# A change to a kernel

A Trainium2 kernel in raw Bass for eight cores. Each change is traced through the code before it is run; then its result is given, and at the end why.

## The inputs

From the reference program:

~~~python
D_MODEL = 1024
BATCH = 1
SEQ = 512
DEPTH = 1
MEM_LEN = 256
MEM_HEADS = 4
MEM_HEAD_DIM = D_MODEL // 8
RET_HEADS = 4
RET_QK_DIM = D_MODEL // 8
RET_V_DIM = D_MODEL // 4
RET_CHUNK = 128
ROPE_BASE = 10000.0
POOL_WINDOWS = (2, 4, 8, 16)
POOL_GROUP = D_MODEL // 8
POOL_WIDTH = POOL_GROUP * len(POOL_WINDOWS)
FFN_HIDDEN = 4 * D_MODEL
N_BRANCHES = 3
EPS = 1e-6
RET_QK_W = RET_HEADS * RET_QK_DIM
RET_V_W = RET_HEADS * RET_V_DIM
MEM_Q_W = MEM_HEADS * MEM_HEAD_DIM
COL_SIZES = (RET_QK_W, RET_QK_W, RET_V_W, RET_V_W, POOL_WIDTH, MEM_Q_W, N_BRANCHES * D_MODEL)
COL_SPLITS = tuple(int(s) for s in np.cumsum(COL_SIZES)[:-1])
IN_PROJ_W = int(sum(COL_SIZES))
kernel_name = "hybrid_retention_pool_memory_encoder"
_drawn_inputs = setup_inputs
def setup_inputs(seed: int = 0) -> dict:
    key = jax.random.key(seed)
    ks = jax.random.split(key, 20)
    f32 = jnp.float32
    def dense(k, shape, fan_in):
        return jax.random.normal(k, shape, f32) * (fan_in ** -0.5)
    base = 1.0 - 2.0 ** (-5.0 - jnp.arange(RET_HEADS, dtype=f32))
    base_logit = jnp.log(base) - jnp.log1p(-base)
    decay_logit = base_logit[None, None, :] + 0.05 * jax.random.normal(ks[3], (DEPTH, 2, RET_HEADS), f32)
    return {
        "x": jax.random.normal(ks[0], (BATCH, SEQ, D_MODEL), f32),
        "mem": jax.random.normal(ks[1], (BATCH, MEM_LEN, D_MODEL), f32),
        "w_in": dense(ks[2], (DEPTH, D_MODEL, IN_PROJ_W), D_MODEL),
        "ret_decay_logit": decay_logit,
        "w_ret_o": dense(ks[4], (DEPTH, RET_V_W, D_MODEL), RET_V_W),
        "w_pool_grp": dense(ks[5], (DEPTH, len(POOL_WINDOWS), POOL_GROUP, POOL_GROUP), POOL_GROUP),
        "pool_scale": 1.0 + 0.1 * jax.random.normal(ks[6], (DEPTH, POOL_WIDTH), f32),
        "w_pool_o": dense(ks[7], (DEPTH, POOL_WIDTH, D_MODEL), POOL_WIDTH),
        "w_mem_kv": dense(ks[8], (DEPTH, D_MODEL, 2 * MEM_Q_W), D_MODEL),
        "w_mem_o": dense(ks[9], (DEPTH, MEM_Q_W, D_MODEL), MEM_Q_W),
        "w_out": dense(ks[10], (DEPTH, D_MODEL, D_MODEL), D_MODEL),
        "w_ff1": dense(ks[11], (DEPTH, D_MODEL, FFN_HIDDEN), D_MODEL),
        "w_ff2": dense(ks[12], (DEPTH, FFN_HIDDEN, D_MODEL), FFN_HIDDEN),
        "norm1_g": 1.0 + 0.05 * jax.random.normal(ks[13], (DEPTH, D_MODEL), f32),
        "norm2_g": 1.0 + 0.05 * jax.random.normal(ks[14], (DEPTH, D_MODEL), f32),
        "mem_norm_g": 1.0 + 0.05 * jax.random.normal(ks[15], (D_MODEL,), f32),
        "final_norm_g": 1.0 + 0.05 * jax.random.normal(ks[16], (D_MODEL,), f32),
    }
def setup_inputs(seed=0):
    import zlib
    import numpy as np
    out = dict(_drawn_inputs(seed))
    spreads = {}
    factors = {'mem_norm_g': 8.0, 'pool_scale': 4.135, 'norm2_g': 3.112}
    for name, (base, spread) in spreads.items():
        noise = np.random.default_rng([zlib.crc32(name.encode()), seed]).standard_normal(out[name].shape)
        drawn = base * np.exp(spread * noise) if base else spread * noise
        out[name] = __import__('jax').numpy.asarray(drawn.astype(out[name].dtype))
    for name, factor in factors.items():
        out[name] = (out[name] * factor).astype(out[name].dtype)
    return out
~~~

## The kernel

This version passes the check below. Parts that the changes do not touch are left out, as marked.

~~~python
from contextlib import ExitStack
import numpy as np
import concourse.bass as bass
from concourse import mybir
FP32 = mybir.dt.float32
FP32R = mybir.dt.float32r
ALU = mybir.AluOpType
ACT = mybir.ActivationFunctionType
AX = mybir.AxisListType
CORES = 8
P = 128
D = 1024
S = 512
TOK = S // CORES
KD = D // P
TT = S // P
M = 256
MT = M // P
HEADS = 4
VD = 256
HALF = D // 2
POOL_WINDOWS = (2, 4, 8, 16)
HALO = max(POOL_WINDOWS) // 2
NEAR = TOK + 2 * HALO
OWN = slice(HALO, HALO + TOK)
HIDDEN = 4 * D
FF_GROUPS = HIDDEN // D
EPS = 1e-6
QK_SCALE = float(P) ** -0.5
BLOCK = 2048
RING = 10
CHUNKS = 3
KB = 1024
SBUF_BASE, SBUF_END = 16512, 229344
STAGES, BLOCKS = {}, 0
for _name, _count in (("k", 2), ("qm", 4), ("gate_r", 4), ("gate_p", 4), ("mk", 2), ("pool", 2), ("gate_m", 4),
                      ("g", 4), ("v", 4), ("o_pool", 2), ("mv", 2), ("o_ret", 4), ("o_mem", 2), ("out", 4),
                      ("ff1_0", 4), ("ff1_1", 4), ("ff1_2", 4), ("ff1_3", 4), ("ff2", 16)):
    STAGES[_name] = (BLOCKS, _count)
    BLOCKS += _count
BANK_USES = ([f"xt{t}{c}" for t in range(TT) for c in range(2)] + [f"k{i}" for i in range(HEADS)]
             + ["qm", "gate_r", "qmT"] + [f"mt{t}{c}" for t in range(MT) for c in range(2)] + ["gate_p"]
             + [f"mk{i}" for i in range(HEADS)] + ["sT0", "sT1", "pool", "ms", "gate_m", "g"]
             + [f"G{q}" for q in range(4)] + ["eT", "mix", "vx", "vy", "yT"] + [f"am{q}" for q in range(4)]
             + ["o_pool", "retT", "ax", "ay", "o_ret", "attT", "o_mem0", "o_mem1", "mrgT0", "out0", "mrgT1", "out1", "x1T0",
                "x1T1"]
             + ["ff1_0", "norm2", "ff1_1", "hidT0", "gain_f", "ff1_2", "hidT1", "ff1_3", "hidT2", "ff2", "hidT3",
                "norm_f"])
BANK_OF = {name: (n % 8, n // 8) for n, name in enumerate(BANK_USES)}
KEY_STAGES = ("k", "mk")
BY_BLOCKS = {"vx": "v", "vy": "v", "ax": "mv", "ay": "mv", "o_mem1": "o_mem", "out1": "out"}
KEY_BLOCKS = [n for stage in KEY_STAGES for n in range(STAGES[stage][0], sum(STAGES[stage]))]
def used_count(n):
    return n + 1 - sum(b <= n for b in KEY_BLOCKS)
def encoder_kernel(nc, x_rot, x_half, mem, stream, params, ident_d, cos_d, sin_d, dist_d, band_d, pair_d,
                   grp_d, gain_rows_d, sel_d, out):
    ctx = ExitStack()
    with ctx:
        top = [SBUF_BASE]
        def at(name, offset, width, dtype=FP32, parts=P):
            assert offset + 4 * width <= SBUF_END, name
            return nc.alloc_sbuf_tensor_at(name, [parts, width], dtype, offset=offset)
        def sb(name, width, dtype=FP32, parts=P):
            offset = -(-top[0] // 32) * 32
            top[0] = offset + 4 * width
            return at(name, offset, width, dtype, parts)
        def region(kb):
            here = [top[0]]
            top[0] += kb * KB
            end = top[0]
            def placed(name, width, dtype=FP32, parts=P):
                offset, here[0] = here[0], here[0] + 4 * width
                assert here[0] <= end, name
                return at(name, offset, width, dtype, parts)
            def again():
                here[0] = end - kb * KB
            return placed, again
        def sem(name):
            return ctx.enter_context(nc.semaphore(name))
        def tiles(t, width):
            return t[:, :].rearrange("p (k s) -> p k s", s=width)
        def r32(ap):
            return ap.bitcast(FP32)
        ring = [sb(f"ring{s}", BLOCK) for s in range(RING)]
        placed, again = region(16)
# ... lines 86 to 88 left out
        memT_hi, memT_lo = tiles(mr_hi, M), tiles(mr_lo, M)
        mem_hi, mem_lo = tiles(mr_hi, D), tiles(mr_lo, D)
        placed, again = region(32)
# ... lines 92 to 100 left out
        placed, again = region(8)
        mem_nat = tiles(placed("mem_nat", MT * D), D)
        again()
        amT = tiles(placed("amT", KD * 256), 256)
        placed, again = region(8)
        kT = tiles(placed("kT", HEADS * S), S)
        again()
        GT = tiles(placed("GT", KD * 256), 256)
        wk_hi, wk_lo = sb("wk_hi", CHUNKS * S, FP32R), sb("wk_lo", CHUNKS * S, FP32R)
        sT_hi, sT_lo = wk_hi[:, 0:2 * S], wk_lo[:, 0:2 * S]
        aT_hi, aT_lo = wk_hi[:, 2 * S:3 * S], wk_lo[:, 2 * S:3 * S]
        placed, again = region(26)
        cos, sin = placed("cos", S), placed("sin", S)
        dist, far, near = (placed(n, TT * TOK) for n in ("dist", "far", "near"))
        swapped = [placed(f"swapped{b}", S) for b in range(2)]
        k_cos, k_sin = placed("k_cos", S), [placed(f"k_sin{b}", S) for b in range(2)]
        mem_squares = placed("mem_squares", D)[:, :]
        qm_nat = placed("qm_nat", S)
        q_swap, q_cos, q_sin = (placed(n, HEADS * TOK) for n in ("q_swap", "q_cos", "q_sin"))
        again()
        pool_nat, expo, scores = placed("pool_nat", S), placed("expo", S), placed("scores", 2 * S)
        mixT, swish, o_nat, att_nat = placed("mixT", 256), placed("swish", S), placed("o_nat", S), placed("att_nat", 256)
        gain_rows, sel = placed("gain_rows", S, parts=2), placed("sel", P, parts=2)
        mkT = tiles(sb("mkT", HEADS * M), M)
        placed, again = region(4)
        junk = placed("square_junk", D)
        again()
        decay = placed("decay", TT * HEADS * TOK)
        hN = tiles(sb("h_near", KD * NEAR), NEAR)
        qT, mqT = sb("qT", HEADS * TOK), sb("mqT", HEADS * TOK)
# ... lines 131 to 134 left out
        g1, g_mem, g2 = (par[:, KD * j:KD * (j + 1)] for j in range(3))
# ... lines 136 to 140 left out
        row_max, row_sum, row_inv = tiny("row_max", 2), tiny("row_sum", 2), tiny("row_inv", 2)
# ... lines 142 to 145 left out
        bank = [ctx.enter_context(nc.psum_tensor(f"bank{b}", [P, S], FP32)) for b in range(8)]
        raw_in = [sem(f"raw_in{s}") for s in range(RING)]
        rows_in = [sem(f"rows_in{s}") for s in range(TT + MT)]
        params_in, ident_in, rope_in, dist_in = sem("params_in"), sem("ident_in"), sem("rope_in"), sem("dist_in")
        late_in, stored = sem("late_in"), sem("stored")
        tail_in, final_in = sem("tail_in"), sem("final_in")
        block_used, keys_done, mem_keys_done = sem("block_used"), sem("keys_done"), sem("mem_keys_done")
        chunk_rounded, chunks_split, chunk_used = sem("chunk_rounded"), sem("chunks_split"), sem("chunk_used")
        turned_rounded, rows_rounded, rows_split = sem("turned_rounded"), sem("rows_rounded"), sem("rows_split")
        scores_set, scores_rounded, rope_set = sem("scores_set"), sem("scores_rounded"), sem("rope_set")
        bank_full = [sem(f"bank_full{b}") for b in range(8)]
        bank_free = [sem(f"bank_free{b}") for b in range(8)]
        consts_set = sem("consts_set")
        squares_summed, msq_set, rms_set, normed = (sem(n) for n in ("squares_summed", "msq_set", "rms_set", "normed"))
        hT_ready, near_ready, memT_ready = sem("hT_ready"), sem("near_ready"), sem("memT_ready")
        logit_abs, logit_exp, log_decay_set, decay_set = (sem(n) for n in ("logit_abs", "logit_exp", "log_decay_set",
                                                                           "decay_set"))
        halves_swapped, sin_done, kT_ready = sem("halves_swapped"), sem("sin_done"), sem("kT_ready")
        qm_copied, q_swapped, q_sin_done, qT_ready = (sem(n) for n in ("qm_copied", "q_swapped", "q_sin_done",
                                                                       "qT_ready"))
        mkT_ready, sT_ready, GT_ready = sem("mkT_ready"), sem("sT_ready"), sem("GT_ready")
        max_set, expo_set, aT_ready, amT_ready = sem("max_set"), sem("expo_set"), sem("aT_ready"), sem("amT_ready")
        expo_rounded = sem("expo_rounded")
        pool_copied, mixT_ready, yT_ready = sem("pool_copied"), sem("mixT_ready"), sem("yT_ready")
        sig_set = sem("sig_set")
        var_set, rstd_set, o_ready, retT_ready = sem("var_set"), sem("rstd_set"), sem("o_ready"), sem("retT_ready")
        att_ready, attT_ready = sem("att_ready"), sem("attT_ready")
# ... lines 173 to 178 left out
        def psum(name):
            return bank[BANK_OF[name][0]]
        def free_sem(name):
            return bank_free[BANK_OF[name][0]]
        def full(name):
            stage = BY_BLOCKS.get(name, name)
            if stage in STAGES:
                first, count = STAGES[stage]
                return block_used, used_count(first + count - 1)
            if name[0] == "k":
                return keys_done, int(name[1]) + 1
            if name[:2] == "mk":
                return mem_keys_done, int(name[2]) + 1
            b = BANK_OF[name][0]
            counted = [u for u in BANK_USES if BANK_OF[u][0] == b and u not in STAGES and u not in BY_BLOCKS
                       and u[0] != "k" and u[:2] != "mk"]
            return bank_full[b], counted.index(name) + 1
        def by_gain(gain, k0, k1, width):
            return gain[:, k0:k1].unsqueeze(2).broadcast_to([P, k1 - k0, width])
        block = ctx.enter_context(nc.Block())
        @block.sync
        def _(sp):
            def load_blocks(stage):
                first, count = STAGES[stage]
                for n in range(first, first + count):
                    if n >= RING:
# ... lines 205 to 207 left out
                        else:
                            sp.wait_ge(block_used, used_count(old))
                    whole = D if n == BLOCKS - 1 else BLOCK
                    sp.dma_start(ring[n % RING][:, 0:whole], stream[n][:, 0:whole]).then_inc(raw_in[n % RING], 16)
# ... lines 212 to 223 left out
            for t in range(MT):
                sp.dma_start(mem_nat[:, t, :], mem[t * P:(t + 1) * P, :]).then_inc(rows_in[TT + t], 16)
            for dst, src in ((band[0:NEAR, :], band_d), (grp[:, :], grp_d), (pair[:, :], pair_d)):
                sp.dma_start(dst, src).then_inc(late_in, 16)
            for stage in list(STAGES)[2:]:
                if stage == "out":
                    sp.wait_ge(GT_ready, 4)
                    for dst, src in ((xh[:, :], x_half), (gain_rows[:, :], gain_rows_d), (sel[:, :], sel_d)):
                        sp.dma_start(dst, src).then_inc(final_in, 16)
# ... lines 233 to 238 left out
        LATE, FINAL = 3 * 16, 3 * 16
        def chunk_free(q):
            if q % KD == KD - 1:
                return keys_done, HEADS
            return chunk_used, q + 1 - q // KD
        @block.tensor
        def _(pe):
            def open_bank(name):
                b, uses = BANK_OF[name]
                if uses:
                    pe.wait_ge(bank_free[b], uses)
            def block_in(n):
                pe.wait_ge(raw_in[n % RING], 16 * (n // RING + 1))
                return ring[n % RING]
            def project(stage, lhs, blocks=None):
                first, count = STAGES[stage]
                dst = psum(stage)
                for b in range(count) if blocks is None else blocks:
                    if b == 0:
                        open_bank(stage)
                    w = block_in(first + b)
                    for kk in range(2):
                        k = 2 * b + kk
                        if first + b == BLOCKS - 1 and kk:
                            pe.wait_ge(tail_in, 16)
                        for half in range(2):
                            c = kk * D + half * HALF
                            last = pe.matmul(dst[half * TOK:(half + 1) * TOK, :], lhs(k), w[:, c:c + HALF],
                                             start=k == 0, stop=k == 2 * count - 1)
                    last.then_inc(block_used, 1)
# ... lines 269 to 285 left out
            def transpose_halves(name, src, first, tiles):
                open_bank(name)
                for c in range(tiles):
                    cols = slice((first + c) * P, (first + c + 1) * P)
                    last = pe.transpose(psum(name)[:, c * P:(c + 1) * P], src[:, cols], ident[:, :])
                last.then_inc(full(name)[0], 1)
            def halves_of(tile):
                return lambda j: tile[:, j * TOK:(j + 1) * TOK]
            def own(k):
                return hN[:, k, OWN]
            def three(dst, wh, wl, xh, xl, first, last):
                pe.matmul(dst, wh, xh, start=first, stop=False)
                pe.matmul(dst, wh, xl, start=False, stop=False)
                return pe.matmul(dst, wl, xh, start=False, stop=last)
            def keys(stage, x_hi, x_lo, width, done):
                for i in range(HEADS):
                    open_bank(f"{stage}{i}")
                for k in range(KD):
                    q = KEY_STAGES.index(stage) * KD + k
                    pe.wait_ge(chunks_split, q + 1)
                    for i in range(HEADS):
                        c = (q % CHUNKS) * S + i * P
                        last = three(psum(f"{stage}{i}")[:, 0:width], wk_hi[:, c:c + P], wk_lo[:, c:c + P],
                                     x_hi[:, k, :], x_lo[:, k, :], k == 0, k == KD - 1)
                        if k == KD - 1:
                            last.then_inc(done, 1)
                    if k < KD - 1:
                        last.then_inc(chunk_used, 1)
            def values(stage, uses, lhs, width):
# ... lines 315 to 318 left out
                for b in range(count):
                    w = block_in(first + b)
                    for kk in range(per):
                        k = b * per + kk
                        for i, half in ((0, 0), (0, 1), (1, 0), (1, 1)):
                            head = 2 * half + i
                            c = kk * HEADS * width + head * width
                            last = pe.matmul(psum(uses[i])[half * TOK:(half + 1) * TOK, 0:width], lhs(k, head),
                                             w[:, c:c + width], start=k == 0, stop=k == KD - 1)
                    last.then_inc(block_used, 1)
            def turn_rows(kind, t, rows, s):
                pe.wait_ge(normed, s + 1)
                for c in range(2):
                    name = f"{kind}{t}{c}"
                    open_bank(name)
                    for j in range(4):
                        f = (4 * c + j) * P
                        last = pe.transpose(psum(name)[:, j * P:(j + 1) * P], rows[:, t, f:f + P], ident[:, :])
                    last.then_inc(full(name)[0], 1)
# ... lines 338 to 344 left out
            project("gate_r", own)
            pe.wait_ge(qm_copied, 1)
            transpose_halves("qmT", qm_nat, 0, 4)
            for t in range(MT):
                turn_rows("mt", t, mem_nat, TT + t)
            project("gate_p", own)
            pe.wait_ge(memT_ready, 2 * MT)
            keys("mk", memT_hi, memT_lo, M, mem_keys_done)
            pe.wait_ge(kT_ready, HEADS)
            pe.wait_ge(qT_ready, 1)
            for jj in range(2):
                name = f"sT{jj}"
                open_bank(name)
                for j in (2 * jj, 2 * jj + 1):
                    for i in range(HEADS):
                        c = (j % 2) * 256 + i * TOK
                        last = pe.matmul(psum(name)[:, c:c + TOK], kT[:, i, j * P:(j + 1) * P],
                                         qT[:, i * TOK:(i + 1) * TOK], start=True, stop=True)
                last.then_inc(full(name)[0], 1)
            first, count = STAGES["pool"]
            open_bank("pool")
            for b in range(count):
                w = block_in(first + b)
                for kk in range(4):
                    k = 4 * b + kk
                    last = pe.matmul(psum("pool")[0:NEAR, :], hN[:, k, :], w[:, kk * S:(kk + 1) * S],
                                     start=k == 0, stop=k == KD - 1)
                last.then_inc(block_used, 1)
            pe.wait_ge(mkT_ready, HEADS)
            open_bank("ms")
            for i in range(2):
                for half in range(2):
                    head = 2 * half + i
                    last = pe.matmul(psum("ms")[half * TOK:(half + 1) * TOK, i * M:(i + 1) * M],
                                     mqT[:, head * TOK:(head + 1) * TOK], mkT[:, head, :], start=True, stop=True)
            last.then_inc(full("ms")[0], 1)
            project("gate_m", own)
            project("g", own)
            pe.wait_ge(rows_split, TT)
            pe.wait_ge(sT_ready, 2)
            for q in range(4):
                name = f"G{q}"
# ... lines 387 to 392 left out
                last.then_inc(full(name)[0], 1)
            pe.wait_ge(expo_set, 2)
            open_bank("eT")
            for mt in range(MT):
# ... lines 397 to 400 left out
            last.then_inc(full("eT")[0], 1)
            pe.wait_ge(pool_copied, 1)
            pe.wait_ge(late_in, LATE)
            open_bank("mix")
# ... lines 405 to 407 left out
            last.then_inc(full("mix")[0], 1)
            pe.wait_ge(GT_ready, 4)
            values("v", ("vx", "vy"), lambda k, head: GT[:, k, head * TOK:(head + 1) * TOK], VD)
            pe.wait_ge(mixT_ready, 1)
# ... lines 412 to 415 left out
            last.then_inc(full("yT")[0], 1)
            pe.wait_ge(rows_split, TT + MT)
            pe.wait_ge(aT_ready, 1)
            for q in range(4):
# ... lines 420 to 431 left out
            pe.wait_ge(amT_ready, 4)
            def am_head(k, head):
                c = (head % 2) * P + (head // 2) * TOK
                return amT[:, k, c:c + TOK]
# ... lines 436 to 442 left out
            def att_head(head):
                return attT[:, (head % 2) * P + (head // 2) * TOK:(head % 2) * P + (head // 2 + 1) * TOK]
            for part in range(2):
                project_part("o_mem", att_head, part)
            def turn_merged(part):
                pe.wait_ge(merged, part + 1)
                transpose_halves(f"mrgT{part}", sig["r"], 2 * part, 2)
# ... lines 450 to 467 left out
            def turn_hidden(g):
                pe.wait_ge(relu_set, g + 1)
                transpose_halves(f"hidT{g}", relu[g % 2], 0, 4)
# ... lines 471 to 483 left out
            def hidden(k):
                return halves_of(hidT[k // KD])(k % KD)
# ... lines 486 to 497 left out
        def _(act):
            def square_rows(s, rows):
                act.wait_ge(rows_in[s], 16)
                if s:
                    act.wait_ge(squares_summed, s)
                act.activation(junk[:, :], rows, ACT.Square, accum_out=ssq[:, s:s + 1]).then_inc(squares_summed, 1)
            def sigmoid(dst, name):
                act.wait_ge(*full(name))
                act.activation(dst[:, :], psum(name)[:, :], ACT.Sigmoid).then_inc(sig_set, 1)
            def round_turned(name, dst):
                act.wait_ge(*full(name))
                act.activation(dst, psum(name)[:, :].rearrange("p (k n) -> p k n", n=P), ACT.Copy)\
                    .then_inc(turned_rounded, 1)
            def round_x(t):
                for c in range(2):
                    round_turned(f"xt{t}{c}", hT_hi[:, 4 * c:4 * c + 4, t * P:(t + 1) * P])
            def round_chunk(q, gain):
                n, k = KEY_BLOCKS[q // 4], q % KD
                act.wait_ge(raw_in[n % RING], 16 * (n // RING + 1))
                if q >= CHUNKS:
                    act.wait_ge(*chunk_free(q - CHUNKS))
                act.activation(wk_hi[:, (q % CHUNKS) * S:(q % CHUNKS + 1) * S],
                               ring[n % RING][:, (q % 4) * S:(q % 4 + 1) * S], ACT.Copy, scale=gain[:, k:k + 1])\
                    .then_inc(chunk_rounded, 1)
            def round_rows(s, dst, src):
                act.wait_ge(normed, s + 1)
                act.activation(dst, src, ACT.Copy).then_inc(rows_rounded, 1)
            for t in range(TT):
                square_rows(t, x_nat[:, t, :])
# ... lines 527 to 539 left out
            act.wait_ge(rope_in, 32)
            act.activation(cos[half:P, :], cos[0:half, :], ACT.Copy).then_inc(rope_set, 1)
            act.activation(sin[0:half, :], sin[half:P, :], ACT.Copy, scale=-1.0).then_inc(rope_set, 1)
            for q in range(6, KD):
                round_chunk(q, g1)
            act.wait_ge(log_decay_set, 1)
            act.activation(decay[:, :], decay[:, :], ACT.Exp).then_inc(decay_set, 1)
            for i in range(HEADS):
# ... lines 548 to 551 left out
                act.activation(dst[0:half, :], src[half:P, :], ACT.Copy)
                act.activation(dst[half:P, :], src[0:half, :], ACT.Copy).then_inc(halves_swapped, 1)
            act.wait_ge(keys_done, HEADS)
            act.wait_ge(near_ready, 1)
            for t in range(TT):
                round_rows(t, row_hi[:, t, :], x_nat[:, t, :])
            act.wait_ge(*full("qm"))
            act.activation(qm_nat[:, :], psum("qm")[:, :], ACT.Copy).then_inc(qm_copied, 1)
            act.wait_ge(qm_copied, 1)
            act.sem_inc(free_sem("qm"), 1)
# ... lines 562 to 567 left out
            act.activation(mqT[:, :].rearrange("p (h n) -> p h n", n=TOK), turned[:, :, 1, :], ACT.Copy)\
                .then_inc(q_swapped, 1)
            act.wait_ge(rows_split, TT)
            for t in range(MT):
                for c in range(2):
                    round_turned(f"mt{t}{c}", memT_hi[:, 4 * c:4 * c + 4, t * P:(t + 1) * P])
            for q in range(KD, KD + CHUNKS):
                round_chunk(q, g_mem)
            sigmoid(sig["p"], "gate_p")
            for q in range(KD + CHUNKS, 2 * KD):
                round_chunk(q, g_mem)
            for i in range(HEADS):
                act.wait_ge(*full(f"mk{i}"))
                act.activation(mkT[:, i, :], psum(f"mk{i}")[:, 0:M], ACT.Copy).then_inc(mkT_ready, 1)
            for t in range(MT):
                round_rows(TT + t, mem_hi[:, t, :], mem_nat[:, t, :])
            for jj in range(2):
                act.wait_ge(scores_set, jj + 1)
                act.activation(sT_hi[:, jj * S:(jj + 1) * S], scores[:, jj * S:(jj + 1) * S], ACT.Copy)\
                    .then_inc(scores_rounded, 1)
            act.wait_ge(*full("pool"))
            act.activation(pool_nat[0:NEAR, :], psum("pool")[0:NEAR, :], ACT.Copy).then_inc(pool_copied, 1)
            act.wait_ge(max_set, 1)
            for i in range(2):
                act.activation(expo[:, i * M:(i + 1) * M], psum("ms")[:, i * M:(i + 1) * M], ACT.Exp,
                               bias=row_max[:, i:i + 1], scale=QK_SCALE,
                               accum_out=row_sum[:, i:i + 1]).then_inc(expo_set, 1)
            sigmoid(sig["m"], "gate_m")
            sigmoid(swish, "g")
            act.wait_ge(*full("eT"))
            act.activation(aT_hi, psum("eT")[:, :], ACT.Copy).then_inc(expo_rounded, 1)
            act.wait_ge(*full("mix"))
            act.activation(mixT[:, :], psum("mix")[:, 0:4 * TOK], ACT.Copy).then_inc(mixT_ready, 1)
            act.wait_ge(*full("retT"))
            act.activation(retT[:, :], psum("retT")[:, :], ACT.Copy).then_inc(retT_ready, 1)
            act.wait_ge(*full("attT"))
            act.activation(attT[:, :], psum("attT")[:, 0:256], ACT.Copy).then_inc(attT_ready, 1)
            for c in range(2):
                act.wait_ge(*full(f"mrgT{c}"))
# ... lines 607 to 610 left out
            def square_hidden(g):
                act.wait_ge(*full(f"hidT{g}"))
                act.activation(hidT[g][:, :], psum(f"hidT{g}")[:, :], ACT.Square).then_inc(hidT_ready, 1)
            square_hidden(0)
            act.wait_ge(*full("gain_f"))
            act.activation(gain_f[:, :], psum("gain_f")[:, :], ACT.Copy).then_inc(gain_set, 1)
            for g in range(1, FF_GROUPS):
                square_hidden(g)
# ... lines 619 to 626 left out
            act.wait_ge(x2_squared, 2)
            act.activation(y[:, HALF // 2:], x2g[:, HALF // 2:], ACT.Copy, scale=rms_f[:, 0:1]).then_inc(y_ready[1], 1)
        @block.vector
        def _(dve):
            steps = [0]
            def link(ins):
                ins.then_inc(vec_step, 1)
                steps[0] += 1
                dve.wait_ge(vec_step, steps[0])
            def mean_square(s):
                if s < TT:
                    dve.wait_ge(squares_summed, s + 1)
                dve.tensor_scalar(msq[:, s:s + 1], ssq[:, s:s + 1], 1.0 / D, EPS, ALU.mult, ALU.add)\
                    .then_inc(msq_set, 1)
            def norm_rows(s, rows):
                dve.wait_ge(rms_set, s + 1)
                dve.tensor_scalar(rows, rows, rms[:, s:s + 1], None, ALU.mult).then_inc(normed, 1)
            def gained(name, dst, gain, k0, k1, width):
                dve.wait_ge(*full(name))
                return dve.tensor_tensor(dst, psum(name)[:, 0:(k1 - k0) * width]
                                         .rearrange("p (k n) -> p k n", n=width),
                                         by_gain(gain, k0, k1, width), ALU.mult)
            def rest_of_turned(name, count, dst, hi):
                dve.wait_ge(turned_rounded, count)
                return dve.tensor_tensor(dst, psum(name)[:, :].rearrange("p (k n) -> p k n", n=P), r32(hi),
                                         ALU.subtract)
            def rest_of_x(t):
                for c in range(2):
                    name = f"xt{t}{c}"
                    tile = (slice(None), slice(4 * c, 4 * c + 4), slice(t * P, (t + 1) * P))
                    rest_of_turned(name, 2 * t + c + 1, hT_lo[tile], hT_hi[tile]).then_inc(free_sem(name), 1)
            def rest_of_chunk(q, gain):
                n, k, c = KEY_BLOCKS[q // 4], q % KD, slice((q % CHUNKS) * S, (q % CHUNKS + 1) * S)
                dve.wait_ge(chunk_rounded, q + 1)
                dve.scalar_tensor_tensor(out=wk_lo[:, c], in0=ring[n % RING][:, (q % 4) * S:(q % 4 + 1) * S],
                                         scalar=gain[:, k:k + 1], in1=r32(wk_hi[:, c]), op0=ALU.mult,
                                         op1=ALU.subtract).then_inc(chunks_split, 1)
            def rest_of_rows(s, dst, src, hi):
                dve.wait_ge(rows_rounded, s + 1)
                dve.tensor_tensor(dst, src, r32(hi), ALU.subtract).then_inc(rows_split, 1)
# ... lines 667 to 735 left out
            for t in range(TT):
                rest_of_rows(t, row_lo[:, t, :], x_nat[:, t, :], row_hi[:, t, :])
            dve.wait_ge(sig_set, 1)
            dve.sem_inc(free_sem("gate_r"), 1)
            dve.wait_ge(q_swapped, 1)
            turned = psum("qmT")[:, :].rearrange("p (h c n) -> p h c n", c=2, n=TOK)
            q_cos_h = q_cos[:, :].rearrange("p (h n) -> p h n", n=TOK)
# ... lines 743 to 751 left out
                        .then_inc(free_sem(f"mt{t}{c}"), 1)
            for t in range(MT):
                for c in range(2):
                    b, uses = BANK_OF[f"mt{t}{c}"]
                    dve.wait_ge(bank_free[b], uses + 1)
            dve.sem_inc(memT_ready, 2 * MT)
            for q in range(KD, 2 * KD):
                rest_of_chunk(q, g_mem)
            for t in range(MT):
                rest_of_rows(TT + t, mem_lo[:, t, :], mem_nat[:, t, :], mem_hi[:, t, :])
            dve.wait_ge(decay_set, 1)
            for jj in range(2):
                name = f"sT{jj}"
                dve.wait_ge(*full(name))
                dve.scalar_tensor_tensor(out=scores[:, jj * S:(jj + 1) * S], in0=psum(name)[:, :], scalar=QK_SCALE,
                                         in1=decay[:, jj * S:(jj + 1) * S], op0=ALU.mult, op1=ALU.mult)\
                    .then_inc(scores_set, 1)
            for jj in range(2):
                c = slice(jj * S, (jj + 1) * S)
                dve.wait_ge(scores_rounded, jj + 1)
                dve.tensor_tensor(sT_lo[:, c], scores[:, c], r32(sT_hi[:, c]), ALU.subtract).then_inc(sT_ready, 1)
            dve.wait_ge(sig_set, 2)
            dve.sem_inc(free_sem("gate_p"), 1)
            dve.wait_ge(mkT_ready, HEADS)
            for i in range(HEADS):
                dve.sem_inc(free_sem(f"mk{i}"), 1)
            dve.wait_ge(sT_ready, 2)
            for jj in range(2):
                dve.sem_inc(free_sem(f"sT{jj}"), 1)
            dve.wait_ge(pool_copied, 1)
            dve.sem_inc(free_sem("pool"), 1)
            dve.wait_ge(*full("ms"))
            link(dve.tensor_reduce(row_max[:, :], psum("ms")[:, :].rearrange("p (h m) -> p h m", m=M), AX.X, ALU.max))
            dve.tensor_scalar(row_max[:, :], row_max[:, :], -QK_SCALE, None, ALU.mult).then_inc(max_set, 1)
            dve.wait_ge(expo_set, 2)
            dve.sem_inc(free_sem("ms"), 1)
            dve.reciprocal(row_inv[:, :], row_sum[:, :])
            def pair_of_tiles(name, dst, q, gain, ready):
                gained(name, dst[:, 2 * q:2 * q + 2, :], gain, 2 * q, 2 * q + 2, 256).then_inc(ready, 1)
                dve.wait_ge(ready, q + 1)
                dve.sem_inc(free_sem(name), 1)
            dve.wait_ge(sig_set, 3)
            dve.sem_inc(free_sem("gate_m"), 1)
            dve.wait_ge(sig_set, 4)
            dve.tensor_tensor(swish[:, :], swish[:, :], psum("g")[:, :], ALU.mult).then_inc(free_sem("g"), 1)
            dve.wait_ge(free_sem("g"), BANK_OF["g"][1] + 1)
            for q in range(4):
                pair_of_tiles(f"G{q}", GT, q, g1, GT_ready)
            dve.wait_ge(expo_rounded, 1)
            dve.tensor_tensor(aT_lo, psum("eT")[:, :], r32(aT_hi), ALU.subtract).then_inc(aT_ready, 1)
            dve.wait_ge(aT_ready, 1)
            dve.sem_inc(free_sem("eT"), 1)
            dve.wait_ge(mixT_ready, 1)
            dve.sem_inc(free_sem("mix"), 1)
            dve.wait_ge(*full("vx"))
            for i, name in enumerate(("vx", "vy")):
                ins = dve.bn_stats(stats[:, 6 * i:6 * i + 6], psum(name)[:, 0:VD])
# ... lines 809 to 811 left out
            link(ins)
            dve.tensor_scalar(ret_var[:, :], moments[:, 1:4:2], EPS, None, ALU.add).then_inc(var_set, 1)
            for i, name in enumerate(("vx", "vy")):
                dve.scalar_tensor_tensor(out=o_nat[:, i * VD:(i + 1) * VD], in0=psum(name)[:, 0:VD],
                                         scalar=moments[:, 2 * i:2 * i + 1], in1=swish[:, i * VD:(i + 1) * VD],
                                         op0=ALU.subtract, op1=ALU.mult).then_inc(free_sem(name), 1)
            dve.wait_ge(free_sem("vy"), BANK_OF["vy"][1] + 1)
            dve.wait_ge(rstd_set, 1)
            for i in range(2):
# ... lines 821 to 829 left out
            dve.tensor_tensor(sig["p"][:, :], sig["p"][:, :], psum("o_pool")[:, :], ALU.mult)\
                .then_inc(free_sem("o_pool"), 1)
            dve.wait_ge(*full("ax"))
            for i, name in enumerate(("ax", "ay")):
                ins = dve.tensor_scalar(att_nat[:, i * P:(i + 1) * P], psum(name)[:, 0:P], row_inv[:, i:i + 1], None,
# ... lines 835 to 837 left out
            dve.sem_inc(free_sem("ax"), 1)
            dve.sem_inc(free_sem("ay"), 1)
# ... lines 840 to 868 left out
            def relu_group(g):
                name = f"ff1_{g}"
                dve.wait_ge(*full(name))
                if g >= 2:
                    dve.wait_ge(*full(f"hidT{g - 2}"))
                dve.tensor_scalar(relu[g % 2][:, :], psum(name)[:, :], 0.0, None, ALU.max).then_inc(relu_set, 1)
                dve.wait_ge(relu_set, g + 1)
                dve.sem_inc(free_sem(name), 1)
# ... lines 877 to 903 left out
        def _(pool):
            pool.memset(minus_half[:, :], -0.5).then_inc(consts_set, 1)
            pool.wait_ge(consts_set, 1)
            def inv_sqrt(dst, src, width):
                return pool.tensor_tensor(dst, src, minus_half[:, 0:width], ALU.pow)
            for t in range(TT):
                pool.wait_ge(msq_set, t + 1)
                inv_sqrt(rms[:, t:t + 1], msq[:, t:t + 1], 1).then_inc(rms_set, 1)
            for s in range(TT, TT + MT):
                pool.wait_ge(msq_set, s + 1)
                inv_sqrt(rms[:, s:s + 1], msq[:, s:s + 1], 1).then_inc(rms_set, 1)
            pool.wait_ge(rope_set, 2)
            for i in range(HEADS):
                pool.wait_ge(halves_swapped, i + 1)
                if i >= 2:
                    pool.wait_ge(kT_ready, i - 1)
                pool.tensor_tensor(k_sin[i % 2][:, :], swapped[i % 2][:, :], sin[:, :], ALU.mult).then_inc(sin_done, 1)
            pool.wait_ge(q_swapped, 1)
            pool.tensor_tensor(q_sin[:, :].rearrange("p (h n) -> p h n", n=TOK),
                               q_swap[:, :].rearrange("p (h n) -> p h n", n=TOK),
                               sin[:, OWN].unsqueeze(1).broadcast_to([P, HEADS, TOK]), ALU.mult)\
                .then_inc(q_sin_done, 1)
            pool.wait_ge(var_set, 1)
            inv_sqrt(ret_rstd[:, :], ret_var[:, :], 2).then_inc(rstd_set, 1)
            pool.wait_ge(ms_f_set, 1)
            inv_sqrt(rms_f[:, :], ms_f[:, :], 2).then_inc(rms_f_set, 1)
def rotated_rows(core):
    return (np.arange(S) + core * TOK - HALO) % S
# ... lines 932 to 956 left out
def blocks_of(w):
    k, cols = w.shape[0] // P, w.shape[1]
    per = BLOCK // cols
    return w.reshape(k // per, per, P, cols).transpose(0, 2, 1, 3).reshape(k // per, P, BLOCK)
def by_halves(w):
    return w.reshape(-1, 2, KD // 2, P, w.shape[1]).transpose(0, 2, 1, 3, 4).reshape(w.shape)
def weight_stream(w_in, w_ret_o, w_pool_o, w_mem_kv, w_mem_o, w_out, w_ff1, w_ff2):
    w = w_in[0]
    q, k, v, g = w[:, 0:512], w[:, 512:1024], w[:, 1024:2048], w[:, 2048:3072]
    pool, mq, gates = w[:, 3072:3584], w[:, 3584:4096], w[:, 4096:]
    parts = {"k": k, "qm": np.concatenate([q, mq], axis=1), "gate_r": gates[:, 0:D], "gate_p": gates[:, D:2 * D],
             "gate_m": gates[:, 2 * D:], "mk": w_mem_kv[0][:, 0:512], "mv": w_mem_kv[0][:, 512:], "pool": pool,
             "g": g, "v": v, "o_pool": w_pool_o[0], "o_mem": w_mem_o[0], "o_ret": by_halves(w_ret_o[0]),
             "out": by_halves(w_out[0]), "ff2": by_halves(w_ff2[0])}
    for j in range(FF_GROUPS):
        parts[f"ff1_{j}"] = by_halves(w_ff1[0][:, j * D:(j + 1) * D])
    return np.ascontiguousarray(np.concatenate([blocks_of(parts[s]) for s in STAGES]))
def kernel(x, mem, w_in, ret_decay_logit, w_ret_o, w_pool_grp, pool_scale, w_pool_o, w_mem_kv, w_mem_o, w_out,
           w_ff1, w_ff2, norm1_g, norm2_g, mem_norm_g, final_norm_g):
    from concourse.bass_utils import run_bass_kernel_spmd
    def by_tile(gain):
        return gain.reshape(-1, P).T
# ... lines 979 to 990 left out
    for core in range(CORES):
# ... lines 992 to 997 left out
    ap = {name: nc.dram_tensor(f"in_{name}", a.shape, FP32, kind="ExternalInput").ap()
          for name, a in in_maps[0].items()}
    out = nc.dram_tensor("out", (P, HALF), FP32, kind="ExternalOutput").ap()
# ... lines 1001 to 1008 left out
~~~

## The check

Each version is built for the chip and then run in the instruction-level simulator with its race detector on. The run must end, and the outputs must be finite and agree with the reference within bounds. A version can fail by a data race, a semaphore race, a deadlock, NaN or inf, wrong values, a read of memory that it has not written, or a refusal by the build. The simulator fills memory that was never written with NaN and refuses most reads of bytes that still belong to an earlier tile.

## Change 1, to the kernel above

~~~diff
--- before.py
+++ after.py
@@ -40,15 +40,15 @@
     BLOCKS += _count
 BANK_USES = ([f"xt{t}{c}" for t in range(TT) for c in range(2)] + [f"k{i}" for i in range(HEADS)]
              + ["qm", "gate_r", "qmT"] + [f"mt{t}{c}" for t in range(MT) for c in range(2)] + ["gate_p"]
-             + [f"mk{i}" for i in range(HEADS)] + ["sT0", "sT1", "pool", "ms", "gate_m", "g"]
+             + [f"tm{q}" for q in range(4)] + ["pool", "ms", "sT0", "sT1", "gate_m", "g"]
              + [f"G{q}" for q in range(4)] + ["eT", "mix", "vx", "vy", "yT"] + [f"am{q}" for q in range(4)]
              + ["o_pool", "retT", "ax", "ay", "o_ret", "attT", "o_mem0", "o_mem1", "mrgT0", "out0", "mrgT1", "out1", "x1T0",
                 "x1T1"]
              + ["ff1_0", "norm2", "ff1_1", "hidT0", "gain_f", "ff1_2", "hidT1", "ff1_3", "hidT2", "ff2", "hidT3",
                 "norm_f"])
 BANK_OF = {name: (n % 8, n // 8) for n, name in enumerate(BANK_USES)}
-KEY_STAGES = ("k", "mk")
-BY_BLOCKS = {"vx": "v", "vy": "v", "ax": "mv", "ay": "mv", "o_mem1": "o_mem", "out1": "out"}
+KEY_STAGES = ("k",)
+BY_BLOCKS = {"tm3": "mk", "vx": "v", "vy": "v", "ax": "mv", "ay": "mv", "o_mem1": "o_mem", "out1": "out"}
 KEY_BLOCKS = [n for stage in KEY_STAGES for n in range(STAGES[stage][0], sum(STAGES[stage]))]
 def used_count(n):
     return n + 1 - sum(b <= n for b in KEY_BLOCKS)
@@ -106,7 +106,10 @@
         kT = tiles(placed("kT", HEADS * S), S)
         again()
         GT = tiles(placed("GT", KD * 256), 256)
-        wk_hi, wk_lo = sb("wk_hi", CHUNKS * S, FP32R), sb("wk_lo", CHUNKS * S, FP32R)
+        placed, again = region(16)
+        wk_hi, wk_lo = placed("wk_hi", CHUNKS * S, FP32R), placed("wk_lo", CHUNKS * S, FP32R)
+        again()
+        tm_hi, tm_lo = (tiles(placed(n, KD * 256, FP32R), 256) for n in ("tm_hi", "tm_lo"))
         sT_hi, sT_lo = wk_hi[:, 0:2 * S], wk_lo[:, 0:2 * S]
         aT_hi, aT_lo = wk_hi[:, 2 * S:3 * S], wk_lo[:, 2 * S:3 * S]
         placed, again = region(26)
@@ -121,7 +124,6 @@
         pool_nat, expo, scores = placed("pool_nat", S), placed("expo", S), placed("scores", 2 * S)
         mixT, swish, o_nat, att_nat = placed("mixT", 256), placed("swish", S), placed("o_nat", S), placed("att_nat", 256)
         gain_rows, sel = placed("gain_rows", S, parts=2), placed("sel", P, parts=2)
-        mkT = tiles(sb("mkT", HEADS * M), M)
         placed, again = region(4)
         junk = placed("square_junk", D)
         again()
@@ -149,7 +151,7 @@
         params_in, ident_in, rope_in, dist_in = sem("params_in"), sem("ident_in"), sem("rope_in"), sem("dist_in")
         late_in, stored = sem("late_in"), sem("stored")
         tail_in, final_in = sem("tail_in"), sem("final_in")
-        block_used, keys_done, mem_keys_done = sem("block_used"), sem("keys_done"), sem("mem_keys_done")
+        block_used, keys_done, tm_rounded, tm_split = sem("block_used"), sem("keys_done"), sem("tm_rounded"), sem("tm_split")
         chunk_rounded, chunks_split, chunk_used = sem("chunk_rounded"), sem("chunks_split"), sem("chunk_used")
         turned_rounded, rows_rounded, rows_split = sem("turned_rounded"), sem("rows_rounded"), sem("rows_split")
         scores_set, scores_rounded, rope_set = sem("scores_set"), sem("scores_rounded"), sem("rope_set")
@@ -163,7 +165,7 @@
         halves_swapped, sin_done, kT_ready = sem("halves_swapped"), sem("sin_done"), sem("kT_ready")
         qm_copied, q_swapped, q_sin_done, qT_ready = (sem(n) for n in ("qm_copied", "q_swapped", "q_sin_done",
                                                                        "qT_ready"))
-        mkT_ready, sT_ready, GT_ready = sem("mkT_ready"), sem("sT_ready"), sem("GT_ready")
+        sT_ready, GT_ready = sem("sT_ready"), sem("GT_ready")
         max_set, expo_set, aT_ready, amT_ready = sem("max_set"), sem("expo_set"), sem("aT_ready"), sem("amT_ready")
         expo_rounded = sem("expo_rounded")
         pool_copied, mixT_ready, yT_ready = sem("pool_copied"), sem("mixT_ready"), sem("yT_ready")
@@ -187,11 +189,9 @@
                 return block_used, used_count(first + count - 1)
             if name[0] == "k":
                 return keys_done, int(name[1]) + 1
-            if name[:2] == "mk":
-                return mem_keys_done, int(name[2]) + 1
             b = BANK_OF[name][0]
             counted = [u for u in BANK_USES if BANK_OF[u][0] == b and u not in STAGES and u not in BY_BLOCKS
-                       and u[0] != "k" and u[:2] != "mk"]
+                       and u[0] != "k"]
             return bank_full[b], counted.index(name) + 1
         def by_gain(gain, k0, k1, width):
             return gain[:, k0:k1].unsqueeze(2).broadcast_to([P, k1 - k0, width])
@@ -348,8 +348,39 @@
             for t in range(MT):
                 turn_rows("mt", t, mem_nat, TT + t)
             project("gate_p", own)
+            first, count = STAGES["mk"]
+            for q in range(4):
+                open_bank(f"tm{q}")
+            pe.wait_ge(q_swapped, 1)
+            for b in range(count):
+                w = block_in(first + b)
+                for k in range(KD):
+                    for head in (2 * b, 2 * b + 1):
+                        c = (k % 2) * 256 + (head % 2) * P + (head // 2) * TOK
+                        last = pe.matmul(psum(f"tm{k // 2}")[:, c:c + TOK],
+                                         w[:, (head % 2) * D + k * P:(head % 2) * D + (k + 1) * P],
+                                         mqT[:, head * TOK:(head + 1) * TOK], start=True, stop=True)
+                    if b == count - 1 and k in (1, 3, 5):
+                        last.then_inc(full(f"tm{k // 2}")[0], 1)
+                last.then_inc(block_used, 1)
+            first, count = STAGES["pool"]
+            open_bank("pool")
+            for b in range(count):
+                w = block_in(first + b)
+                for kk in range(4):
+                    k = 4 * b + kk
+                    last = pe.matmul(psum("pool")[0:NEAR, :], hN[:, k, :], w[:, kk * S:(kk + 1) * S],
+                                     start=k == 0, stop=k == KD - 1)
+                last.then_inc(block_used, 1)
+            pe.wait_ge(tm_split, KD)
             pe.wait_ge(memT_ready, 2 * MT)
-            keys("mk", memT_hi, memT_lo, M, mem_keys_done)
+            open_bank("ms")
+            for i in range(2):
+                for k in range(KD):
+                    last = three(psum("ms")[:, i * M:(i + 1) * M], tm_hi[:, k, i * P:(i + 1) * P],
+                                 tm_lo[:, k, i * P:(i + 1) * P], memT_hi[:, k, :], memT_lo[:, k, :],
+                                 k == 0, k == KD - 1)
+            last.then_inc(full("ms")[0], 1)
             pe.wait_ge(kT_ready, HEADS)
             pe.wait_ge(qT_ready, 1)
             for jj in range(2):
@@ -361,23 +392,6 @@
                         last = pe.matmul(psum(name)[:, c:c + TOK], kT[:, i, j * P:(j + 1) * P],
                                          qT[:, i * TOK:(i + 1) * TOK], start=True, stop=True)
                 last.then_inc(full(name)[0], 1)
-            first, count = STAGES["pool"]
-            open_bank("pool")
-            for b in range(count):
-                w = block_in(first + b)
-                for kk in range(4):
-                    k = 4 * b + kk
-                    last = pe.matmul(psum("pool")[0:NEAR, :], hN[:, k, :], w[:, kk * S:(kk + 1) * S],
-                                     start=k == 0, stop=k == KD - 1)
-                last.then_inc(block_used, 1)
-            pe.wait_ge(mkT_ready, HEADS)
-            open_bank("ms")
-            for i in range(2):
-                for half in range(2):
-                    head = 2 * half + i
-                    last = pe.matmul(psum("ms")[half * TOK:(half + 1) * TOK, i * M:(i + 1) * M],
-                                     mqT[:, head * TOK:(head + 1) * TOK], mkT[:, head, :], start=True, stop=True)
-            last.then_inc(full("ms")[0], 1)
             project("gate_m", own)
             project("g", own)
             pe.wait_ge(rows_split, TT)
@@ -571,20 +585,12 @@
             for t in range(MT):
                 for c in range(2):
                     round_turned(f"mt{t}{c}", memT_hi[:, 4 * c:4 * c + 4, t * P:(t + 1) * P])
-            for q in range(KD, KD + CHUNKS):
-                round_chunk(q, g_mem)
             sigmoid(sig["p"], "gate_p")
-            for q in range(KD + CHUNKS, 2 * KD):
-                round_chunk(q, g_mem)
-            for i in range(HEADS):
-                act.wait_ge(*full(f"mk{i}"))
-                act.activation(mkT[:, i, :], psum(f"mk{i}")[:, 0:M], ACT.Copy).then_inc(mkT_ready, 1)
-            for t in range(MT):
-                round_rows(TT + t, mem_hi[:, t, :], mem_nat[:, t, :])
-            for jj in range(2):
-                act.wait_ge(scores_set, jj + 1)
-                act.activation(sT_hi[:, jj * S:(jj + 1) * S], scores[:, jj * S:(jj + 1) * S], ACT.Copy)\
-                    .then_inc(scores_rounded, 1)
+            for k in range(KD):
+                if k % 2 == 0:
+                    act.wait_ge(*full(f"tm{k // 2}"))
+                act.activation(tm_hi[:, k, :], psum(f"tm{k // 2}")[:, (k % 2) * 256:(k % 2 + 1) * 256], ACT.Copy,
+                               scale=g_mem[:, k:k + 1]).then_inc(tm_rounded, 1)
             act.wait_ge(*full("pool"))
             act.activation(pool_nat[0:NEAR, :], psum("pool")[0:NEAR, :], ACT.Copy).then_inc(pool_copied, 1)
             act.wait_ge(max_set, 1)
@@ -592,6 +598,12 @@
                 act.activation(expo[:, i * M:(i + 1) * M], psum("ms")[:, i * M:(i + 1) * M], ACT.Exp,
                                bias=row_max[:, i:i + 1], scale=QK_SCALE,
                                accum_out=row_sum[:, i:i + 1]).then_inc(expo_set, 1)
+            for t in range(MT):
+                round_rows(TT + t, mem_hi[:, t, :], mem_nat[:, t, :])
+            for jj in range(2):
+                act.wait_ge(scores_set, jj + 1)
+                act.activation(sT_hi[:, jj * S:(jj + 1) * S], scores[:, jj * S:(jj + 1) * S], ACT.Copy)\
+                    .then_inc(scores_rounded, 1)
             sigmoid(sig["m"], "gate_m")
             sigmoid(swish, "g")
             act.wait_ge(*full("eT"))
@@ -755,8 +767,25 @@
                     b, uses = BANK_OF[f"mt{t}{c}"]
                     dve.wait_ge(bank_free[b], uses + 1)
             dve.sem_inc(memT_ready, 2 * MT)
-            for q in range(KD, 2 * KD):
-                rest_of_chunk(q, g_mem)
+            dve.wait_ge(sig_set, 2)
+            dve.sem_inc(free_sem("gate_p"), 1)
+            for k in range(KD):
+                name = f"tm{k // 2}"
+                dve.wait_ge(tm_rounded, 2 * (k // 2 + 1))
+                dve.scalar_tensor_tensor(out=tm_lo[:, k, :], in0=psum(name)[:, (k % 2) * 256:(k % 2 + 1) * 256],
+                                         scalar=g_mem[:, k:k + 1], in1=r32(tm_hi[:, k, :]), op0=ALU.mult,
+                                         op1=ALU.subtract).then_inc(tm_split, 1)
+            dve.wait_ge(tm_split, KD)
+            for q in range(4):
+                dve.sem_inc(free_sem(f"tm{q}"), 1)
+            dve.wait_ge(pool_copied, 1)
+            dve.sem_inc(free_sem("pool"), 1)
+            dve.wait_ge(*full("ms"))
+            link(dve.tensor_reduce(row_max[:, :], psum("ms")[:, :].rearrange("p (h m) -> p h m", m=M), AX.X, ALU.max))
+            dve.tensor_scalar(row_max[:, :], row_max[:, :], -QK_SCALE, None, ALU.mult).then_inc(max_set, 1)
+            dve.wait_ge(expo_set, 2)
+            dve.sem_inc(free_sem("ms"), 1)
+            dve.reciprocal(row_inv[:, :], row_sum[:, :])
             for t in range(MT):
                 rest_of_rows(TT + t, mem_lo[:, t, :], mem_nat[:, t, :], mem_hi[:, t, :])
             dve.wait_ge(decay_set, 1)
@@ -770,22 +799,9 @@
                 c = slice(jj * S, (jj + 1) * S)
                 dve.wait_ge(scores_rounded, jj + 1)
                 dve.tensor_tensor(sT_lo[:, c], scores[:, c], r32(sT_hi[:, c]), ALU.subtract).then_inc(sT_ready, 1)
-            dve.wait_ge(sig_set, 2)
-            dve.sem_inc(free_sem("gate_p"), 1)
-            dve.wait_ge(mkT_ready, HEADS)
-            for i in range(HEADS):
-                dve.sem_inc(free_sem(f"mk{i}"), 1)
             dve.wait_ge(sT_ready, 2)
             for jj in range(2):
                 dve.sem_inc(free_sem(f"sT{jj}"), 1)
-            dve.wait_ge(pool_copied, 1)
-            dve.sem_inc(free_sem("pool"), 1)
-            dve.wait_ge(*full("ms"))
-            link(dve.tensor_reduce(row_max[:, :], psum("ms")[:, :].rearrange("p (h m) -> p h m", m=M), AX.X, ALU.max))
-            dve.tensor_scalar(row_max[:, :], row_max[:, :], -QK_SCALE, None, ALU.mult).then_inc(max_set, 1)
-            dve.wait_ge(expo_set, 2)
-            dve.sem_inc(free_sem("ms"), 1)
-            dve.reciprocal(row_inv[:, :], row_sum[:, :])
             def pair_of_tiles(name, dst, q, gain, ready):
                 gained(name, dst[:, 2 * q:2 * q + 2, :], gain, 2 * q, 2 * q + 2, 256).then_inc(ready, 1)
                 dve.wait_ge(ready, q + 1)
@@ -964,8 +980,9 @@
     w = w_in[0]
     q, k, v, g = w[:, 0:512], w[:, 512:1024], w[:, 1024:2048], w[:, 2048:3072]
     pool, mq, gates = w[:, 3072:3584], w[:, 3584:4096], w[:, 4096:]
+    mk = w_mem_kv[0][:, 0:512].reshape(D, HEADS, P).transpose(1, 2, 0).reshape(HEADS * P, D)
     parts = {"k": k, "qm": np.concatenate([q, mq], axis=1), "gate_r": gates[:, 0:D], "gate_p": gates[:, D:2 * D],
-             "gate_m": gates[:, 2 * D:], "mk": w_mem_kv[0][:, 0:512], "mv": w_mem_kv[0][:, 512:], "pool": pool,
+             "gate_m": gates[:, 2 * D:], "mk": mk, "mv": w_mem_kv[0][:, 512:], "pool": pool,
              "g": g, "v": v, "o_pool": w_pool_o[0], "o_mem": w_mem_o[0], "o_ret": by_halves(w_ret_o[0]),
              "out": by_halves(w_out[0]), "ff2": by_halves(w_ff2[0])}
     for j in range(FF_GROUPS):
~~~

### Trace

1. The diff, in order.
 - `BANK_USES`: `mk0..3, sT0, sT1, pool, ms` becomes `tm0..3, pool, ms, sT0, sT1`. `KEY_STAGES` drops `mk`. `tm3` joins `BY_BLOCKS`.
 - SBUF: `wk_hi/wk_lo` move into a 16 KiB region overlaid by `tm_hi/tm_lo`; `mkT` goes.
 - Semaphores: `tm_rounded`, `tm_split` arrive; `mem_keys_done`, `mkT_ready` go; `full` loses its `mk` case.
 - PE: a `tm` product per head, then `pool`, then split `ms`, then `sT`.
 - ACT: eight `tm_hi` writes replace the chunk rounding; `mem_hi` and `sT_hi` move behind the exponentials.
 - DVE: `tm_lo` writes, with the frees and softmax steps moved up.
 - Host: `mk` is stored transposed per head.

2. Banks. `xt` fills n=0..7, `k` 8..11, `qm` 12, `gate_r` 13, `qmT` 14, `mt00..mt11` 15..18, `gate_p` 19. Then `tm0..tm3` are 20..23 (banks 4..7), `pool` 24 (bank 0), `ms` 25 (bank 1), `sT0` 26 (bank 2), `sT1` 27 (bank 3), `gate_m` 28, `g` 29. Ten names replace ten, so later banks keep their places. Predecessors: `tm0` after `qm`, `tm1` after `gate_r`, `tm2` after `qmT`, `tm3` after `mt00`, `pool` after `mt01`, `ms` after `mt10`, `sT0` after `mt11`, `sT1` after `gate_p`. `gate_m` needs `tm0`, `g` needs `tm1`, G0..G3 need `tm2`, `tm3`, `pool`, `ms`, and `eT`, `mix` need `sT0`, `sT1`. Each of these names gets one free increment, and PE opens them in list order.

3. Block counts. k holds blocks 0-1, qm 2-5, gate_r 6-9, gate_p 10-13, mk 14-15, pool 16-17. `KEY_BLOCKS` is [0, 1], so `used_count(14)` = 13. PE adds 4+4+4 = 12 before mk, 13 after its first block, 14 after its second. `full("tm3")` is (`block_used`, 14), and the increment sits on the last matmul, k=7 of b=1. `full("pool")` is 16, raised by the second pool block. SP refilling slot 4 (n=24, old=14) waits for 13. Lines 205-207 are left out; the printed `else` serves every block outside the k stage. Stream order k, qm, gate_r, gate_p, mk, pool still matches PE order.

4. `full` for the others. Bank 4 counts `xt20`, then `tm0`: value 2. `k in (1, 3, 5)` with b=1 raises `tm0`, `tm1`, `tm2` once each. Bank 2 counts `xt10`, `mt11`, `sT0`: value 3. No other name starts with `mk`, so dropping that filter changes no count.

5. Does the host layout match? `reshape(D, HEADS, P).transpose(1, 2, 0)` gives row head*128+d, column c. `blocks_of` sees 512 rows and 1024 columns, per=2, so block b holds heads 2b, 2b+1 and column (head%2)*1024 + c. PE reads `w[:, (head % 2) * D + k * P:...]`: partition d, columns c. That lhsT against `mqT` [d, token] gives tm[c, token], summed over d. Scaling by `g_mem[:, k:k+1]` acts on partition c of tile k, where the old code scaled the weight. Agreement holds.

6. Head order. Column (head%2)*128 + (head//2)*64 puts h0, h2, h1, h3 in 64-wide strips. `tm_hi[:, k, 0:128]` is h0, h2, so `ms` columns 0..255 carry head 0 on partitions 0-63 and head 2 on 64-127. The old loop put head 2*half+i at (half, i): the same.

7. Accumulation bits. Every `tm` matmul is start and stop over its own 64 columns; clearing bits leaves finished data, as the Trainium skill's PSUM page says. In `ms` the i=0 group ends before the i=1 group starts, so the second clear harms nothing. Output [128, 256] in fp32 is half a bank.

8. Is `mqT` written when PE reads it? PE waits `q_swapped` 1, and the printed `mqT` activation carries that increment. Lines 562-567 are left out; any increment there would come from an earlier ACT instruction. The reading taken here is a single increment, on the `mqT` write. The read is covered on that reading.

9. Overlay. `wk_hi` occupies 0-6 KiB, `wk_lo` 6-12, `tm_hi` 0-8, `tm_lo` 8-16. Could `tm_hi` land on chunks still being read? ACT waits `full("tm0")`, from a matmul issued after all the k keys; the skill's TensorE page says matmuls complete in program order. PE took `chunks_split` for each chunk, so DVE's accesses ended too. In return, `sT_hi` (0-4) is written after `max_set`, hence after `full("ms")`, the last read of `tm`; `sT_lo` (6-10) follows `scores_rounded`. `aT` follows later still. The total is unchanged: 12+4 KiB before, 16 now.

10. ACT and DVE on one `tm` bank. ACT reads both halves; DVE waits `tm_rounded` 2*(k//2+1), i.e. 2, 2, 4, 4, ... 8, so ACT has left the bank. PE left it at `full`. DVE's operands are one PSUM tensor, one SBUF tensor and an SBUF pointer scalar, all starting at partition 0; legal. The frees follow `tm_split` 8.

11. `memT` against `mem_hi`. Both lie in `mr_hi`, so `mem_hi` may be written only after `ms`. The old wait on the mk banks is gone. ACT now waits `max_set` first, which DVE raises after `full("ms")`. `mem_lo` on DVE follows that same wait. The write is ordered.

12. The 26 KiB region is the delicate place: `pool_nat` lies on `cos`, `expo` on `sin`. Pool matmuls formerly followed `qT_ready`; now they precede it. Can ACT write `pool_nat` while DVE reads `cos` or Pool reads `sin` for q? PE reaches `pool` only past `open_bank("tm3")`, which needs `mt00` freed. DVE frees it in the mt loop, printed after `q_cos_h` is set up. Lines 743-751 hold the q work; `dve.wait_ge(q_sin_done, 1)` is not printed, and its order against the mt loop is not visible. The hidden lines begin with the q operands and end with the mt loop's tail. With that order, DVE's q reads and Pool's `sin` read precede the free. The k reads are earlier still. `scores` on `dist`, `far`, `near` comes after `decay_set`.

13. Cycles. After mt, DVE waits `sig_set` 2: ACT needs only `gate_p`, which precedes `tm`. PE `tm` needs frees already given. ACT `tm` needs PE; DVE `tm_lo` needs ACT. PE `pool` needs `mt01`; ACT copies it; DVE passes `pool_copied`. PE `ms` needs `tm_split` 8, done before. DVE gives `max_set`, ACT `expo_set`, then `mem_hi`. PE `sT` needs `gate_p` and `mt11`, both freed; scores, `sT_hi`, `sT_lo` follow. ACT's `gate_m` sigmoid comes next, and PE already has `tm0` free. No cycle is visible.

14. Small values. `row_inv` follows `expo_set` 2; `row_max` keeps its `link`. `tm` goes through `three` with hi and lo parts, so precision stays near the old split.

15. Forecast. No printed line gives a fault. The riskiest new access is ACT's earlier write of `pool_nat` over `cos`; `open_bank("tm3")`, fed by DVE's `mt00` free, closes it if the hidden q lines stand before the mt loop. A pass is expected, with a data race there the leading alternative.

Verdict before the run: it passes the check (chance of passing: 85 in 100).

### Result

The version passed the check. It also gave the right result on a Trainium2 chip.

## Why change 1 passed

A near version failed with a data race:

~~~text
PsumBankConflict: PSUM bank conflict (core 0): DVE READ(bank4) and the earlier Activation READ(bank4) both use PSUM bank 4, partitions 0-31, and nothing orders them: the earlier instruction is Activation instruction #48 and engine DVE is only synchronized with Activation instructions through #47.
Prior Instruction I-1404 : ACT Activation out=[dt.float32r@tm_hi_80_set+256:[[2048, 128], [1, 256]]] in=[dt.float32@bank4_set+256:[[512, 128], [1, 256]], 0, dt.float32@params_119_set+9:[[36, 128], [1, 1]], 0] func=ActivationFunctionType.Copy  update:S[tm_rounded]++1
[cut]
~~~

From that version to this one:

~~~diff
--- before.py
+++ after.py
@@ -772,5 +772,5 @@
             for k in range(KD):
                 name = f"tm{k // 2}"
-                dve.wait_ge(tm_rounded, k + 1)
+                dve.wait_ge(tm_rounded, 2 * (k // 2 + 1))
                 dve.scalar_tensor_tensor(out=tm_lo[:, k, :], in0=psum(name)[:, (k % 2) * 256:(k % 2 + 1) * 256],
                                          scalar=g_mem[:, k:k + 1], in1=r32(tm_hi[:, k, :]), op0=ALU.mult,
~~~

The spot where the near version failed is one PSUM bank read by two engines. Each `tm` bank holds two k tiles. ACT reads each half into `tm_hi`, adding one to `tm_rounded` each time, and DVE reads the same half for `tm_lo`.

The near version waited `k + 1`. For k=0 that is 1, so DVE could read the first half of `tm0` in bank 4 while ACT was still reading columns 256 to 511 of it. The message shows exactly this: the ACT read is `bank4_set+256`, writing `tm_hi_80_set+256`, the k=1 activation, and DVE is synchronized only through the activation before it.

The passing line, `dve.wait_ge(tm_rounded, 2 * (k // 2 + 1))`, waits 2, 2, 4, 4, 6, 6, 8, 8: ACT has finished both halves before DVE touches the bank. The wait of `k + 1` did cover the `tm_hi` half that DVE takes as input; the bank is what collides. The rule is on the Trainium skill's PSUM page and in the message: two engines may not access one bank and quadrant at once, two reads and disjoint columns included. By that page the near version would also risk the collision error, and wrong data in the colliding reads, on a chip; no chip run of that version is shown.

PE is out of each bank before ACT starts, through `full(f"tm{k // 2}")`, whose increment sits on the bank's last matmul.

The trace in hindsight. The forecast was right. Step 10 decided it: it recounted the DVE waits as 2, 2, 4, 4 up to 8 and concluded that ACT has left the bank, which is the very point on which the near version failed. Steps 3, 9 and 11 hold on recount: 14 for `full("tm3")`, 16 for `full("pool")`, `mem_hi` behind `max_set`.

Step 12 rested on the left-out lines 743-751 for the order of the q work against the `mt00` free, and step 8 on lines 562-567 for a single `q_swapped` increment. The pass leaves no fault reported at either place, without showing those lines.

To carry over. When two engines each read the same quadrants of a PSUM bank that packs several tiles, check that the second engine's wait covers all of the first engine's reads of that bank that are not ordered behind the second engine's, not just the read of its own tile.
